# A change to a kernel

A Trainium2 kernel in raw Bass. Each change is traced through the code before it is run; then its result is given, and at the end why.

## The inputs

From the reference program:

~~~python
D_MODEL = 1024
BATCH = 1
SEQ = 512
DEPTH = 2
GRID_W = 64
CTX_LEN = 256
N_Q_HEADS = 8
N_KV_HEADS = 2
GQA_GROUP = N_Q_HEADS // N_KV_HEADS
HEAD_DIM = 128
ATTN_WIDTH = N_Q_HEADS * HEAD_DIM
KV_WIDTH = N_KV_HEADS * HEAD_DIM
ROPE_THETA = 10000.0
ROPE_FREQS = HEAD_DIM // 4
Q_BLOCK = 128
ATTN_SCALE = 1.0 / math.sqrt(HEAD_DIM)
GMLP_WIDTH = D_MODEL
GMLP_GROUPS = 4
GMLP_GROUP_DIM = GMLP_WIDTH // GMLP_GROUPS
CHUNK = 128
CONV_WIDTH = D_MODEL
CONV_KERNEL = 31
CONV_PAD = CONV_KERNEL // 2
N_BRANCHES = 3
D_FF = 4 * D_MODEL
EPS = 1e-6
Q_OFF = 0
K_OFF = Q_OFF + ATTN_WIDTH
V_OFF = K_OFF + KV_WIDTH
GU_OFF = V_OFF + KV_WIDTH
GV_OFF = GU_OFF + GMLP_WIDTH
CG_OFF = GV_OFF + GMLP_WIDTH
GATE_OFF = CG_OFF + 2 * CONV_WIDTH
IN_COLS = GATE_OFF + N_BRANCHES * D_MODEL
DEPTH_2 = 1
HEAD_DIM_2 = 64
GDN_HEADS = 6
GDN_CONV = 4
GDN_CHUNK = 64
GDN_WIDTH = GDN_HEADS * HEAD_DIM_2
NSA_HEADS = 6
NSA_KV_HEADS = 2
NSA_GROUP = NSA_HEADS // NSA_KV_HEADS
CMP_LEN = 32
WINDOW = 512
def setup_inputs(seed=0):
    out = dict(first_inputs(seed))
    for name, value in second_inputs(seed + 1).items():
        if name != "x":
            out[name + "_2"] = value
    return out
def setup_inputs(seed=0):
    import zlib
    import numpy as np
    out = dict(_drawn_inputs(seed))
    spreads = {}
    factors = {'ctx': 4.208,
     'q_norm_g': 8.0,
     'k_norm_g': 8.0,
     'conv_b': 7.147,
     'conv_norm_b': 8.0,
     'norm_mix_2': 5.479,
     'gdn_norm_2': 8.0,
     'nsa_q_norm_2': 8.0,
     'nsa_k_norm_2': 8.0,
     'cmp_pos_2': 6.276,
     'norm_ffn_2': 4.411}
    for name, (base, spread) in spreads.items():
        noise = np.random.default_rng([zlib.crc32(name.encode()), seed]).standard_normal(out[name].shape)
        drawn = base * np.exp(spread * noise) if base else spread * noise
        out[name] = __import__('jax').numpy.asarray(drawn.astype(out[name].dtype))
    for name, factor in factors.items():
        out[name] = (out[name] * factor).astype(out[name].dtype)
    return out
~~~

## The kernel

This version passes the check below. Parts that the changes do not touch are left out, as marked.

~~~python
from contextlib import ExitStack
import numpy as np
import concourse.bass as bass
from concourse import mybir
F32 = mybir.dt.float32
ALU = mybir.AluOpType
ACT = mybir.ActivationFunctionType
AX = mybir.AxisListType
P = 128
DM = 1024
KT = DM // P
TOK, CTX = 512, 256
NALL = TOK + CTX
MT, CT = TOK // P, CTX // P
AT = MT + CT
DEPTH = 2
HEADS, KVH, HD = 8, 2, 128
# ... lines 18 to 25 left out
    def __init__(self, sem, per_run, base=0):
        self.sem, self.per_run, self.base = sem, per_run, base
    def at(self, run, n):
        return self.sem, self.base + sum(self.per_run[:run]) + n
class Chain:
    def __init__(self, engine, sem):
        self.engine, self.sem, self.n, self.turn, self.per_turn = engine, sem, 0, 0, 0
    def link(self, instruction):
        instruction.then_inc(self.sem, 1)
        self.n += 1
        self.engine.wait_ge(self.sem, self.n + self.turn)
    def note(self, instruction):
        instruction.then_inc(self.sem, 1)
        self.n += 1
    def meet(self, back=0):
        self.engine.wait_ge(self.sem, self.n - back + self.turn)
    def enter(self, i, steps):
        self.turn, self.entry, self.steps = i * steps, self.n, steps
    def leave(self, turns):
        assert self.n - self.entry == self.steps, (self.n - self.entry, self.steps)
        self.turn, self.n = 0, self.entry + turns * self.steps
def build_program(nc, t, out):
    ctx = ExitStack()
    with ctx:
# ... lines 50 to 53 left out
        def signal(name, *per_run, after=None):
            if after is not None:
                return Signal(after.sem, per_run, after.base + sum(after.per_run))
            return Signal(semaphore(name), per_run)
# ... lines 58 to 74 left out
        cstate = sbuf("cstate", [P, 384])
# ... lines 76 to 82 left out
        psum = ctx.enter_context(nc.psum_tensor("psum", [P, 8 * 512], F32))
        mods = nc.dram_tensor("mods", (DEPTH, 2, 6 * DM), F32, kind="Internal").ap()
        def bank(b, n=512, at=0):
            return psum[:, b * 512 + at:b * 512 + at + n]
# ... lines 87 to 176 left out
        BR = [KT] * (3 * DEPTH)
        s_bg_ps = signal("bg_ps", *BR)
        s_bg_sb = signal("bg_sb", *BR)
        s_bo_ps = signal("bo_ps", *BR)
        s_bo_sb = signal("bo_sb", *BR)
# ... lines 182 to 249 left out
        def mlp_pe(pe, take, run):
# ... lines 251 to 254 left out
            for kind, e in MLP_BLOCKS:
# ... lines 256 to 261 left out
                for q, g in enumerate(units_of[kind, e]):
                    a, b, c, d = mlp_set(g)
                    if kind == "up":
                        lo, hi = slice(q * P, q * P + P), slice(256 + q * P, 256 + q * P + P)
# ... lines 266 to 272 left out
                    else:
                        lo, hi = slice(q * P, q * P + P), slice(half + q * P, half + q * P + P)
# ... lines 275 to 307 left out
        def mlp_act(fn, act, ch, run, add_pair=None, norm_pair=None):
# ... lines 309 to 311 left out
            for kind, e in MLP_BLOCKS:
                for q, g in enumerate(units_of[kind, e]):
# ... lines 314 to 323 left out
                    if kind == "up":
                        h = group(n, e)
                        act.wait_ge(*s_pr_out.at(run, g + 1))
                        ch.note(fn(h[:, q, :], h[:, q, :], ACT.Relu))
                        ch.note(fn(h[:, 2 + q, :], h[:, 2 + q, :], ACT.Relu))
                        ch.meet(back=1)
                        fn(h[:, q, :], h[:, q, :], ACT.Square)
                        ch.meet()
# ... lines 332 to 338 left out
        def mlp_dve(dve, ch, run, into, early=None, before_last=None, add_pair=None, norm_pair=None):
# ... lines 340 to 343 left out
            def up_sums(e):
# ... lines 345 to 349 left out
                ch.note(tt(a21, a11, a21, ALU.subtract))
# ... lines 351 to 363 left out
            def down_sums(e):
# ... lines 365 to 369 left out
                ch.note(tt(b12, b22, b12, ALU.subtract))
                ch.link(tt(t_[:, 1, :, :], b22, t_[:, 0, :, :], ALU.subtract))
                tt(t_[:, 2, :, :], t_[:, 1, :, :], b21, ALU.subtract).then_inc(s_w2_t.sem, 1)
            def group_sums(e):
# ... lines 374 to 379 left out
                ch.note(tt(a21, a11, a21, ALU.subtract))
# ... lines 381 to 401 left out
            def down_unit(e, q, g):
# ... lines 403 to 408 left out
                if not fresh:
                    ch.note(tt(y12, y12, p5, ALU.add))
                    ch.note(tt(y11, y11, p1, ALU.add))
                    ch.note(tt(y22, y22, p5, ALU.add))
                dve.wait_ge(*s_pr_ps.at(run, 7 * g + 3))
                tt(u2, p1, bank(b), ALU.add).then_inc(s_pr_mid.sem, 1)
                if not fresh:
                    dve.wait_ge(*s_pr_ps.at(run, 7 * g + 4))
                    ch.note(tt(y21, y21, bank(d), ALU.subtract))
# ... lines 418 to 461 left out
        def cols(w, c0, r0=0):
            v = w[r0:r0 + DM, :].rearrange("(t p) n -> p t n", p=P)
            return lambda i: v[:, :, bass.ds(c0 + i * COLS, COLS)]
        CH2 = 64
        NCH = TOK // CH2
        H2, D2, KV2 = 6, 64, 2
        QKV = 3 * H2 * D2
# ... lines 469 to 471 left out
        PJ_END = MT * PJW
        XW = TOK + CTAPS - 1
        NSAH = 6
        assert TOK // 64 <= 16, "every selection block is among the top 16, so selection keeps them all"
        assert TOK <= 512, "the window covers every earlier token"
        KEYS = 32
        hflat = ht[:, :, :].rearrange("p a b -> p (a b)")
# ... lines 479 to 484 left out
        conv_in = rc[:, PJ_END:PJ_END + 9 * XW].rearrange("p (c n) -> p c n", c=9)
        conv_out = ra[:, 0:9 * TOK].rearrange("p (c n) -> p c n", c=9)
        pj = rc[:, 0:PJ_END].rearrange("p (t n) -> p t n", t=MT)
# ... lines 488 to 495 stand in the diff
        lt, qkt = by_unit(rc[:, PJ_END:PJ_END + 3072]), by_unit(rc[:, PJ_END + 3072:PJ_END + 6144])
        lm = by_unit(kvflat)
        bt = by_unit(ktflat, 4)
        MASKS = ("prefix", "far", "near", "pair", "pair_t", "l2", "l4", "l8", "l16", "l32", "same", "first", "last")
        mask = {m: xtail[:, i * P:(i + 1) * P] for i, m in enumerate(MASKS)}
        levels = xtail[:, 5 * P:10 * P].rearrange("p (m n) -> p m n", m=5)
# ... lines 502 to 508 stand in the diff
        cmask = gflat[:, 128:256].rearrange("p (t n) -> p t n", t=MT)
        PAIRS = NSAH // 2
        hT = hflat[:, 0:9 * TOK].rearrange("p (g n) -> p g n", g=9)
        kcd = kvflat[:, 0:4 * TOK].rearrange("p (g n) -> p g n", g=4)
# ... lines 513 to 538 left out
        s_cv_ps = signal("cv_ps", 9, after=s_att_s)
        s_cv_sb = signal("cv_sb", 9, after=s_att_e)
        s_pj_ps = signal("pj_ps", 16, after=s_att_t)
        s_pj_sb = signal("pj_sb", 16, after=s_att_pt)
        s_cv_done = signal("cv_done", 9, after=s_att_p)
        s_cv_act = signal("cv_act", 9, after=s_att_sb)
        s_tm_ps = signal("tm_ps", 9, after=s_att_o)
        s_tm_sb = signal("tm_sb", 9, after=s_bg_sb)
# ... lines 547 to 554 stand in the diff
        s_lt_ps = signal("lt_ps", 8, after=s_sv_ps)
        s_lt_sb = signal("lt_sb", 8)
        s_x0 = signal("x0", 8)
        s_bt = signal("bt", 40)
        s_p1_ps = signal("p1_ps", 40)
# ... lines 560 to 570 stand in the diff
        s_s_up = signal("s_up", 9)
        s_par3 = signal("par3", 16 * 3)
        s_nt_ps = signal("nt_ps", 13)
        s_nt_sb = signal("nt_sb", 13)
# ... lines 575 to 588 left out
        s_nsa_sq = signal("nsa_sq", 1, after=s_pads)
        s_nsa_q = signal("nsa_q", 1, after=s_nsa_sq)
        s_nsa_rt = signal("nsa_rt", 1, after=s_ws_ready)
        s_cdup = signal("cdup", 1, after=s_nsa_rt)
        s_nsa_ss = signal("nsa_ss", 1, after=s_qkv_roped)
        s_nsa_rs = signal("nsa_rs", 1, after=s_nsa_ss)
# ... lines 595 to 608 left out
        def bc(ap, n):
            return ap.unsqueeze(2).to_broadcast([ap.shape[0], ap.shape[1], n])
        def rep(ap, r):
            return ap.unsqueeze(1).to_broadcast([ap.shape[0], r, ap.shape[1]])
        def by_head(ap):
            return ap.rearrange("p (h d) -> p h d", d=D2)
# ... lines 615 to 628 left out
        def second_pool(pool, ch, load):
# ... lines 630 to 650 left out
            last.then_inc(s_nsa_sq.sem, 1)
            pool.wait_ge(*s_nsa_rs.at(0, 1))
            for off, h, gain, at in NORMED:
                for i in range(MT):
# ... lines 655 to 661 stand in the diff
                for br, (off, h, gain, at) in enumerate(NORMED[1:]):
                    k_ = twice(by_head(pj[:, i, off:off + 2 * D2]))
                    g_ = rows2[:, gain:gain + D2].unsqueeze(1).unsqueeze(1).to_broadcast([P, 2, 2, D2])
                    last = pool.tensor_tensor(kdup[:, i, br, :].rearrange("p (h e d) -> p h e d", h=2, e=2), k_, g_,
# ... lines 666 to 668 left out
            pool.wait_ge(*s_s_up.at(0, NCH + 1))
# ... lines 670 to 673 left out
        def second_act(act, ch, fn, root, norm_root, norm_out):
# ... lines 675 to 688 left out
            for c in range(9):
                act.wait_ge(*s_tm_ps.at(0, c + 1))
                fn(qkv2[:, :, c * P:(c + 1) * P], bank(4 + c % 4).rearrange("p (t n) -> p t n", t=MT)).then_inc(s_tm_sb.sem, 1)
            act.wait_ge(*s_sm_dve.at(0, 1))
            fn(small[:, EY, :], small[:, AB, :], ACT.Exp, scale=-1.0).then_inc(s_sm_act.sem, 1)
            fn(rows2[:, R_AL:R_AL + 6], rows2[:, R_AL:R_AL + 6], ACT.Exp).then_inc(s_sm_act.sem, 1)
            fn(small[:, BETA, :].rearrange("p (t h) -> p t h", t=MT), pj[:, :, O_B:O_B + 6], ACT.Sigmoid).then_inc(s_sm_act.sem, 1)
            act.wait_ge(*s_sm_dve.at(0, 2))
            fn(small[:, LN_, :], small[:, UU, :], ACT.Ln).then_inc(s_sm_act.sem, 1)
            act.wait_ge(*s_sm_dve.at(0, 4))
            fn(small[:, EGC, :], small[:, GC, :], ACT.Exp)
            fn(small[:, EKD, :], small[:, KD, :], ACT.Exp)
            fn(glast[:, :, :], glast[:, :, :], ACT.Exp).then_inc(s_sm_act.sem, 1)
            act.wait_ge(*s_sm_dve.at(0, 5))
# ... lines 703 to 711 stand in the diff
                act.wait_ge(*s_dec_ps.at(0, u + 1))
                for h in range(3):
                    at = 6 * i + h0 + h
                    fn(lm[:, u, h, :], bank(4 * (u % 2), P, h * P), ACT.Exp, scale=-1.0,
                       bias=small[:, GC, at:at + 1])
                    last = fn(qkt[:, u, h, :], bank(4 * (u % 2) + 1, P, h * P), ACT.Exp,
                              bias=small[:, NGC, at:at + 1])
                last.then_inc(s_dec_sb.sem, 1)
            for u in range(8):
                act.wait_ge(*s_lt_ps.at(0, u + 1))
# ... lines 722 to 745 stand in the diff
                dst = kcd[:, g, :] if g < 4 else hT[:, g - 4, :]
                fn(dst, bank(g % 4), ACT.Copy, scale=D2 ** -0.5 if 4 <= g < 7 else 1.0).then_inc(s_nt_sb.sem, 1)
            fn(pj[:, :, O_GATE:O_GATE + 18], pj[:, :, O_GATE:O_GATE + 18], ACT.Sigmoid).then_inc(s_sm_act.sem, 1)
            for i in range(MT):
# ... lines 750 to 804 left out
        def second_pe(pe, take, turn, norm_turn, product, token_major):
            M = ((0, TOK),)
# ... lines 807 to 812 left out
            for c in range(9):
# ... lines 814 to 818 left out
                if c == 1:
                    pe.wait_ge(*s_par2.at(0, 16 * 13))
                    for a in range(9):
                        turn(bank(5, CTAPS, CTAPS * a), rb[0:CTAPS, a * P:(a + 1) * P])
                    for j in range(2):
                        turn(bank(5, 1, 52 + j), rb[0:1, 2176 + j * P:2176 + (j + 1) * P])
                    turn(bank(6, 64), rb[0:64, 2432:2560]).then_inc(s_col2_ps.sem, 1)
# ... lines 826 to 828 left out
            for c in range(9):
# ... lines 830 to 834 left out
                for i in range(MT):
                    last = turn(bank(4 + c % 4, P, i * P), conv_out[:, c, i * P:(i + 1) * P])
                last.then_inc(s_tm_ps.sem, 1)
            pe.wait_ge(*s_sm_dve.at(0, 3))
            pe.wait_ge(*s_cv_sb.at(0, 9))
            for k, m in enumerate(("prefix", "same", "first", "last")):
                last = pe.matmul(bank(0, 24, 24 * k), mask[m], small[:, G, :], start=True, stop=True)
            last.then_inc(s_gs_ps.sem, 1)
# ... lines 843 to 856 stand in the diff
                if u >= 2:
                    pe.wait_ge(*s_lq.at(0, u - 1))
                for h in range(3):
                    at = 6 * i + h0 + h
                    gb = small[:, G, at:at + 1].to_broadcast([P, P])
# ... lines 862 to 870 stand in the diff
            for u in range(8):
                for h in range(3):
                    last = turn(bank(u, P, h * P), lm[:, u, h, :])
                last.then_inc(s_lt_ps.sem, 1)
# ... lines 875 to 883 stand in the diff
                    if u >= 2:
                        pe.wait_ge(*s_p1_sb.at(0, 8 * level + u - 1))
                    for h in range(3):
                        last = pe.matmul(bank(u % 2, P, h * P), bt[:, u % 4, h, :], xi[:, u, h, :],
# ... lines 888 to 891 left out
                for u in range(8):
# ... lines 893 to 897 left out
                    for h in range(3):
                        pe.matmul(bank(2 + u % 3, P, h * P), xit[:, u, h, :], lm[:, u, h, :], start=True, stop=True)
                        last = pe.matmul(bank(5 + u % 3, P, h * P), lm[:, u, h, :], xit[:, u, h, :],
                                         start=True, stop=True)
                    last.then_inc(s_xx_ps.sem, 1)
# ... lines 903 to 941 stand in the diff
            pe.wait_ge(*s_cdup.at(0, 1))
            for g in range(13):
                if g == 4:
# ... lines 945 to 947 left out
                for i in range(MT):
                    last = turn(bank(g % 4, P, i * P), heads_slab(g, i))
# ... lines 950 to 958 left out
            for k in range(2):
                last = turn(bank(5, P, P * k), hidc[:, k * P:(k + 1) * P])
# ... lines 961 to 971 left out
            for g in range(PAIRS):
                last = turn(bank(7, 32, 32 * g), ckd[:, D2 * g:D2 * g + P])
# ... lines 974 to 976 left out
            for i in range(MT):
                for g in range(PAIRS):
                    for e in range(2):
                        r = slice(D2 * e, D2 * e + D2)
# ... lines 981 to 984 left out
            for i in range(MT):
                for g in range(PAIRS):
                    for e in range(2):
                        m = 2 * (PAIRS * i + g) + e
                        last = turn(bank(m // 4, P, (m % 4) * P)[0:32, :], csc5[:, e, i, g, :])
            last.then_inc(s_ct_ps.sem, 1)
            def scores(u):
# ... lines 992 to 995 left out
                for e in range(2):
                    r = slice(D2 * e, D2 * e + D2)
# ... lines 998 to 1020 left out
            for u in range(NUNITS):
# ... lines 1022 to 1026 left out
                for e in range(2):
                    for k in range(nsa[u][0] + 1):
                        last = turn(bank(4 + e, P, k * P), nprobs[u % 3][:, e, k * P:(k + 1) * P])
# ... lines 1030 to 1044 left out
            for g in range(4):
                r = slice(D2 * (g % 2), D2 * (g % 2) + D2)
# ... lines 1047 to 1049 left out
            for k in range(3):
                for i in range(MT):
                    last = turn(bank(k, P, i * P), pj[:, i, k * P:(k + 1) * P])
# ... lines 1053 to 1056 left out
            token_major(s_xw_ps, 0, s_x_mid_part, 4, MT, ycm, (),
                        after=lambda g: norm_turn(5, g - 6, xn_b) if g >= 6 else None)
# ... lines 1059 to 1061 left out
        def second_dve(dve, ch, norm_row, norm_out):
            tt, ts, stt = dve.tensor_tensor, dve.tensor_scalar, dve.scalar_tensor_tensor
            def sm(r):
                return small[:, r, :]
            def th(ap):
                return ap.rearrange("p (t h) -> p t h", t=MT)
            def copy(dst, src_):
                return dve.tensor_copy(dst, src_)
# ... lines 1070 to 1072 left out
            ch.note(copy(vflat[:, 0:36], bank(5, 36)))
            ch.note(copy(vflat[:, 36:38], bank(5, 2, 52)))
            copy(vflat[:, 64:128], bank(6, 64)).then_inc(s_col2_sb.sem, 1)
            dve.wait_ge(*s_col2_sb.at(0, 1))
            ch.link(dve.memset(conv_in[:, :, 0:CTAPS - 1], 0.0))
            for c in range(9):
                dve.wait_ge(*s_cv_sb.at(0, c + 1))
                w_ = lambda k: vflat[:, CTAPS * c + k:CTAPS * c + k + 1]
                ch.link(ts(conv_out[:, c, :], conv_in[:, c, 0:TOK], w_(0), None, ALU.mult))
                for k in range(1, CTAPS):
                    step = stt(conv_out[:, c, :], conv_in[:, c, k:k + TOK], w_(k), conv_out[:, c, :],
# ... lines 1084 to 1088 left out
            stt(sm(AB), sm(XA), -1.0, sm(XA), op0=ALU.mult, op1=ALU.max).then_inc(s_sm_dve.sem, 1)
# ... lines 1090 to 1093 left out
            ch.note(stt(sm(EY), sm(UU), 1.0, sm(EY), op0=ALU.subtract, op1=ALU.subtract))
# ... lines 1095 to 1097 left out
            ch.link(stt(sm(LN_), sm(XA), 0.0, sm(LN_), op0=ALU.max, op1=ALU.add))
# ... lines 1099 to 1101 left out
            ch.note(copy(sm(GC), bank(0, 24)))
            ch.note(ts(sm(NGC), bank(0, 24), -1.0, None, ALU.mult))
            ch.link(copy(glast[:, :, :], bank(0, 48, 48).rearrange("p (a n) -> p a n", a=2)))
            tt(sm(KD), bank(0, 24, 24), sm(GC), ALU.subtract).then_inc(s_sm_dve.sem, 1)
            dve.wait_ge(*s_tm_sb.at(0, 9))
            for i in range(MT):
                sq = ra[:, 768 * i:768 * (i + 1)]
                ch.link(tt(sq, qkv2[:, i, 0:768], qkv2[:, i, 0:768], ALU.mult))
                last = dve.tensor_reduce(ss[:, SQ + 12 * i:SQ + 12 * i + 12], by_head(sq), AX.X, ALU.add)
                ch.note(last) if i < MT - 1 else last.then_inc(s_sm_dve.sem, 1)
            dve.wait_ge(*s_sm_act.at(0, 6))
            ch.link(dve.reciprocal(rstd[:, SQ:SQ + 48], ss[:, SQ:SQ + 48]))
            for i in range(MT):
                q_ = rstd[:, SQ + 12 * i:SQ + 12 * i + 6]
                ch.link(ts(q_, q_, D2 ** -0.5, None, ALU.mult))
                last = tt(by_head(qkv2[:, i, 0:768]), by_head(qkv2[:, i, 0:768]),
                          bc(rstd[:, SQ + 12 * i:SQ + 12 * i + 12], D2), ALU.mult)
                ch.link(last) if i < MT - 1 else last.then_inc(s_qk2.sem, 1)
            dve.wait_ge(*s_qk2.at(0, 1))
            for i in range(MT):
                a = slice(6 * i, 6 * i + 6)
                ch.link(tt(by_head(kbe[:, i, :]), by_head(qkv2[:, i, 384:768]), bc(small[:, BETA, a], D2), ALU.mult))
                ch.link(tt(by_head(kbe[:, i, :]), by_head(kbe[:, i, :]), bc(small[:, EGC, a], D2), ALU.mult))
                last = tt(by_head(qkv2[:, i, 768:1152]), by_head(qkv2[:, i, 768:1152]), bc(small[:, BETA, a], D2),
                          ALU.mult)
                ch.note(last) if i < MT - 1 else last.then_inc(s_vb2.sem, 1)
            for u in range(8):
                i, h0 = u // 2, 3 * (u % 2)
                dve.wait_ge(*s_dec_sb.at(0, u + 1))
                for h in range(3):
                    at = 6 * i + h0 + h
                    ch.note(stt(lm[:, u, h, :], bank(4 * (u % 2) + 2, P, h * P), small[:, BETA, at:at + 1],
# ... lines 1134 to 1140 stand in the diff
            last.then_inc(s_qd2.sem, 1)
            dve.wait_ge(*s_nsa_sq.at(0, 1))
            dve.tensor_reduce(nss.rearrange("p (t h) -> p t h", t=MT), nsq.rearrange("p t (h d) -> p t h d", d=D2),
                              AX.X, ALU.add).then_inc(s_nsa_ss.sem, 1)
            dve.wait_ge(*s_lq.at(0, 8))
            for u in range(8):
                dve.wait_ge(*s_lt_sb.at(0, u + 1))
                ch.note(tt(xit[:, u, :, :], lt[:, u, :, :], rep(mask["pair_t"], 3), ALU.mult))
                ch.link(tt(xi[:, u, :, :], lm[:, u, :, :], rep(mask["pair"], 3), ALU.mult))
                ch.note(tt(xit[:, u, :, :], rep(ident[:, :], 3), xit[:, u, :, :], ALU.subtract))
# ... lines 1151 to 1153 left out
            with dve.Fori(0, 5) as level:
# ... lines 1155 to 1161 left out
                for u in range(8):
# ... lines 1163 to 1167 left out
                    tt(xit[:, u, :, :], xit[:, u, :, :], bank(5 + u % 3, 384).rearrange("p (h n) -> p h n", h=3),
                           ALU.subtract).then_inc(s_xx_sb.sem, 1)
                dve.wait_ge(*s_xx_sb.at(0, 8 * level + 8))
            dve.wait_ge(*s_p1_ps.at(0, 40))
            for i in range(MT):
                last = tt(by_head(kdec[:, i, :]), by_head(qkv2[:, i, 384:768]), bc(small[:, EKD, 6 * i:6 * i + 6], D2),
                          ALU.mult)
# ... lines 1175 to 1198 stand in the diff
                dve.wait_ge(*s_nt_sb.at(0, 2 + 2 * s))
                for par in range(2):
                    r = slice(D2 * par, D2 * par + D2)
                    z = kcd[r, 2 * s:2 * s + 2, :].rearrange("p h (r b) -> p b h r", b=16)
                    for a in range(2):
                        at = 64 + 32 * s + 16 * a + par
                        for h in range(2):
                            last = tt(kp[r, s, 8 * a:8 * a + 8, h, 0:KEYS - 1], z[:, par::2, h, a:a + KEYS - 1],
                                      bc(vflat[r, at:at + 15:2], KEYS - 1), ALU.add)
                last.then_inc(s_kp.sem, 1)
            dve.wait_ge(*s_oi_sb.at(0, NCH))
            for i in range(MT):
                sq = qkv2[:, i, 384:768]
                ch.link(tt(sq, qkv2[:, i, 0:384], qkv2[:, i, 0:384], ALU.mult))
                last = dve.tensor_reduce(ss[:, SQ + 6 * i:SQ + 6 * i + 6], by_head(sq), AX.X, ALU.add)
                ch.note(last) if i < MT - 1 else last.then_inc(s_sm_dve.sem, 1)
            dve.wait_ge(*s_sm_act.at(0, 9))
            ch.link(dve.reciprocal(rstd[:, SQ:SQ + 24], ss[:, SQ:SQ + 24]))
            for i in range(MT):
                o_ = by_head(qkv2[:, i, 0:384])
                ch.link(tt(o_, o_, bc(rstd[:, SQ + 6 * i:SQ + 6 * i + 6], D2), ALU.mult))
                ch.link(tt(o_, o_, rep(rows2[:, R_GN:R_GN + D2], 6), ALU.mult))
                last = tt(pj[:, i, O_Z:O_Z + 384], pj[:, i, O_Z:O_Z + 384], qkv2[:, i, 0:384], ALU.mult)
                ch.note(last) if i < MT - 1 else last.then_inc(s_sm_dve.sem, 1)
            dve.wait_ge(*s_hct_ps.at(0, 1))
            copy(hidT[:, :, :], bank(5, 256).rearrange("p (k n) -> p k n", k=2)).then_inc(s_hct_sb.sem, 1)
            dve.wait_ge(*s_ck_ps.at(0, 1))
            ch.link(copy(ck[:, :, :], bank(6, 256)[0:32, :].rearrange("p (j d) -> p j d", j=4)))
            ch.link(tt(ctmp.rearrange("p (j d) -> p j d", j=2), ck[:, 0:2, :], ck[:, 0:2, :], ALU.mult))
            dve.tensor_reduce(ss[0:32, SY:SY + 2], by_head(ctmp), AX.X, ALU.add).then_inc(s_sm_dve.sem, 1)
            dve.wait_ge(*s_sm_act.at(0, 10))
            ch.link(dve.reciprocal(rstd[0:32, SY:SY + 2], ss[0:32, SY:SY + 2]))
            ch.link(tt(ck[:, 0:2, :], ck[:, 0:2, :], bc(rstd[0:32, SY:SY + 2], D2), ALU.mult))
# ... lines 1232 to 1236 left out
            copy(ckT[:, :, :], bank(7, 96).rearrange("p (g n) -> p g n", g=3)).then_inc(s_ckt_sb.sem, 1)
# ... lines 1238 to 1245 left out
            tt(sc, sc, bc(rstd[:, SQ + 24:SQ + 48], KEYS), ALU.subtract).then_inc(s_cs_mx.sem, 1)
# ... lines 1247 to 1250 left out
            for e in range(2):
                c_ = rstd[:, SQ + 12 * e:SQ + 12 * e + 12].rearrange("p (i g) -> p i g", i=MT)
                ch.note(tt(c_, c_, gate_of[:, e, 0, :, :], ALU.mult))
                for i in range(MT):
                    ch.note(tt(csc5[:, e, i, :, :], csc5[:, e, i, :, :], rep(cmask[:, i, :], PAIRS), ALU.mult))
            ch.meet()
            tt(sc, sc, bc(rstd[:, SQ:SQ + 24], KEYS), ALU.mult).then_inc(s_cs_p.sem, 1)
# ... lines 1258 to 1305 left out
        def _(sp):
            loaded = [0]
            def fetch(src, freed, width=COLS, sixteen=False, four=False):
# ... lines 1309 to 1312 left out
                dst = ring[:, slot, :, 0:width]
                if sixteen:
                    dst = ring[:, slot, :, :].rearrange("p a b -> p (a b)").rearrange("p (t n) -> p t n", t=16)
                if four:
                    dst = down_block(slot)
                sp.dma_start(dst, src).then_inc(wl[slot], 16)
# ... lines 1319 to 1328 left out
            for l in range(DEPTH):
# ... lines 1330 to 1352 left out
                for b, (gi, wo) in enumerate(((1, "w_gmlp_o"), (0, "w_attn_o"))):
                    for c in range(2):
                        fetch(cols(w, GATE_OFF + gi * DM)(c), gate_free)
                        fetch(cols(t[wo][l], 0)(c), out_free)
                        gate_free, out_free = s_bg_ps.at(3 * l + b, 4 * c + 4), s_bo_ps.at(3 * l + b, 4 * c + 4)
                fetch(cols(w, GATE_OFF + 2 * DM)(0), gate_free)
                fetch(cols(w, GATE_OFF + 2 * DM)(1), out_free)
                for c in range(2):
                    fetch(cols(t["w_conv_o"][l], 0)(c), s_bg_ps.at(3 * l + 2, 4 * c + 4))
# ... lines 1362 to 1380 left out
        def _(pool):
            ch = Chain(pool, chain_sem["pool"])
            def load(dst, src, name):
                pool.dma_start(dst, src).then_inc(name.sem, 16)
# ... lines 1385 to 1410 left out
            for l in range(DEPTH):
# ... lines 1412 to 1437 left out
                for b in range(3):
                    run = 3 * l + b
                    for j in range(KT):
                        pool.wait_ge(*s_bo_sb.at(run, j + 1))
# ... lines 1442 to 1474 left out
        def _(act):
            ch = Chain(act, chain_sem["act"])
            def fn(out_, in_, f=ACT.Copy, **kw):
                return act.activation(out_, in_, f, **kw)
# ... lines 1479 to 1495 left out
            def drain(name, l, out_name, out_of, base, f, after=None):
# ... lines 1497 to 1503 left out
            def attention(l):
# ... lines 1505 to 1513 left out
                heads = [u for u in range(len(us)) if us[u][4]]
                def head(o):
                    h, col = us[heads[o]][0:2]
# ... lines 1517 to 1548 left out
            def gates_out(l, b, j):
                run = 3 * l + b
                act.wait_ge(*s_bg_ps.at(run, j + 1))
# ... lines 1552 to 1565 left out
            for l in range(DEPTH):
# ... lines 1567 to 1601 left out
                for h in range(HEADS + KVH):
                    act.wait_ge(*s_qk_ps.at(l, h + 1))
                    dst = q_cm[:, h, :] if h < HEADS else kt[:, h - HEADS, :]
# ... lines 1605 to 1611 left out
                drain(s_cgb_ps, l, s_cgb_sb, lambda j, v, a, m: conv_slot(j + 1, PAD + v * (TOK + 2 * PAD), m),
                      4, ACT.Sigmoid)
                for b in range(3):
                    run = 3 * l + b
                    for c in range(2):
# ... lines 1617 to 1629 left out
                        for j in range(4 * c, 4 * c + 4):
# ... lines 1631 to 1637 left out
                            last.then_inc(s_bo_sb.sem, 1)
# ... lines 1639 to 1664 left out
        def _(pe):
# ... lines 1666 to 1671 left out
            def turn(out_, in_):
                k = in_.shape[0]
                return pe.transpose(out_, in_, ident[0:k, 0:k])
# ... lines 1675 to 1740 left out
            def attention(l):
                us = units(l)
                heads = [u for u in range(len(us)) if us[u][4]]
                def scores(u):
                    h, col, _, tiles, _ = us[u]
# ... lines 1746 to 1757 left out
                def head(u):
                    h, col, _, tiles, _ = us[u]
# ... lines 1760 to 1788 left out
            for l in range(DEPTH):
# ... lines 1790 to 1819 left out
                for b in range(2):
                    token_major(s_qkv_ps, l, s_qkv_sb, b * n, n, ht, [s_cols_ready.at(l, 1)] if b == 0 else (),
                                after=qkv_late)
# ... lines 1823 to 1826 left out
                channel_major(s_gu_ps, l, s_gu_sb, 2, 0, ht, l, [s_vec_sb.at(0, 1)] if l else (),
                              after=(lambda j: late(LATE0 + j)) if l == 0 else None)
# ... lines 1829 to 1860 left out
                for b, rhs in enumerate((u_cm, q_cm, u_cm)):
# ... lines 1862 to 1870 left out
                    for c in range(2):
                        if b == 2 and c:
                            pass
                        elif b == 2:
                            channel_major(s_bg_ps, run, s_bg_sb, 1, 4, ht, l, [s_bg_sb.at(run - 1, KT), s_mean_sb.at(l, 1)])
                            slot = take()
                            for j in range(4, KT):
# ... lines 1878 to 1880 left out
                                product(4 + 2 * (j % 2), slot, j % 4, ht, streams(l)).then_inc(s_bg_ps.sem, 1)
# ... lines 1882 to 1906 left out
                pe.wait_ge(*s_bo_sb.at(3 * l + 2, KT))
                token_major(s_y_ps, l, s_y_sb, n, n, acc, (),
                            after=lambda g: norm_turn(2 * l + 1, g - n - 2, y_tm) if g >= n + 2 else None)
# ... lines 1910 to 1914 left out
        def _(dve):
            ch = Chain(dve, chain_sem["dve"])
            tt, ts, stt = dve.tensor_tensor, dve.tensor_scalar, dve.scalar_tensor_tensor
# ... lines 1918 to 1961 left out
            def normalise_heads(l):
# ... lines 1963 to 1967 left out
                for u, (b, i) in enumerate(tiles):
                    heads = 4 if b < 2 else KVH
# ... lines 1970 to 1982 left out
                    def halves(ap):
# ... lines 1984 to 1993 left out
            def convolve(l):
                n = TOK if NT[l] == MT else GW - 2 * PAD
                halves = ((0, n // 2), (n // 2, n - n // 2))
# ... lines 1997 to 2049 left out
            for l in range(DEPTH):
# ... lines 2051 to 2072 left out
                for b in range(3):
                    for i in range(n if b < 2 else AT):
                        dve.wait_ge(*s_qkv_sb.at(l, g + 1))
                        heads = 4 if b < 2 else KVH
# ... lines 2077 to 2162 left out
    same = i // 64 == j // 64
# ... lines 2164 to 2199 left out
~~~

## The check

Each version is built for the chip and then run in the instruction-level simulator with its race detector on. The run must end, and the outputs must be finite and agree with the reference within bounds. A version can fail by a data race, a semaphore race, a deadlock, NaN or inf, wrong values, a read of memory that it has not written, or a refusal by the build. The simulator fills memory that was never written with NaN and refuses most reads of bytes that still belong to an earlier tile.

## Change 1, to the kernel above

~~~diff
--- before.py
+++ after.py
@@ -488,8 +488,11 @@
         qkv2 = rb[:, 0:MT * QKV].rearrange("p (t n) -> p t n", t=MT)
         kbe = rb[:, MT * QKV:MT * QKV + 1536].rearrange("p (t n) -> p t n", t=MT)
         kdec = ktflat.rearrange("p (t n) -> p t n", t=MT)
-        qT = hflat[0:D2, 0:3072].rearrange("p (h n) -> p h n", h=H2)
-        kT = hflat[0:D2, 3072:6144].rearrange("p (h n) -> p h n", h=H2)
+        HP = H2 // 2
+        qT = hflat[:, 0:HP * TOK].rearrange("p (g n) -> p g n", g=HP)
+        kT = hflat[:, HP * TOK:2 * HP * TOK].rearrange("p (g n) -> p g n", g=HP)
+        def one_head(ap, h, i):
+            return ap[D2 * (h % 2):D2 * (h % 2) + D2, h // 2, i * P:(i + 1) * P]
         def by_unit(ap, n=8):
             return ap.rearrange("p (u h n) -> p u h n", u=n, h=3)
         xi, xit = by_unit(ra[:, 0:3072]), by_unit(ra[:, 3072:6144])
@@ -502,7 +505,7 @@
         NSM = 12
         small = xtail[:, 13 * P:13 * P + NSM * 24].rearrange("p (r n) -> p r n", r=NSM)
         XA, AB, EY, UU, G, GC, NGC, KD, EGC, EKD, LN_, BETA = range(NSM)
-        state = cstate[0:D2, :]
+        state = cstate[:, :].rearrange("p (g d) -> p g d", g=HP)
         glast = sbuf("glast", [P, 2, 24])
         R_AL, R_DT, R_GN, R_QN, R_KN, R_CM = 0, 6, 16, 80, 144, 336
         cneg = gflat[:, 0:128].rearrange("p (t n) -> p t n", t=MT)
@@ -547,8 +550,8 @@
         s_sm_dve = signal("sm_dve", 16)
         s_sm_act = signal("sm_act", 16)
         s_gs_ps = signal("gs_ps", 1)
-        s_h2_ps = signal("h2_ps", 18, after=s_bg_ps)
-        s_h2_sb = signal("h2_sb", 18, after=s_bo_sb)
+        s_h2_ps = signal("h2_ps", 9, after=s_bg_ps)
+        s_h2_sb = signal("h2_sb", 9, after=s_bo_sb)
         s_dec_ps = signal("dec_ps", 8, after=s_bo_ps)
         s_dec_sb = signal("dec_sb", 8)
         s_lq = signal("lq", 8, after=s_att_mx)
@@ -560,11 +563,13 @@
         s_p1_sb = signal("p1_sb", 40)
         s_xx_ps = signal("xx_ps", 40)
         s_xx_sb = signal("xx_sb", 40)
-        s_wu_ps = signal("wu_ps", 8)
-        s_w_sb = signal("w_sb", 8)
-        s_u_sb = signal("u_sb", 8)
+        s_wu_ps = signal("wu_ps", MT)
+        s_w_sb = signal("w_sb", MT)
+        s_u_sb = signal("u_sb", MT)
         s_vs_ps = signal("vs_ps", 8)
         s_vn = signal("vn", 8)
+        s_qs_ps = signal("qs_ps", 8)
+        s_kv_ps = signal("kv_ps", 8)
         s_o2_ps = signal("o2_ps", 8)
         s_o2_sb = signal("o2_sb", 8)
         s_oi_sb = signal("oi_sb", 8)
@@ -655,7 +660,7 @@
                     p_ = by_head(pj[:, i, off:off + h * D2])
                     last = pool.tensor_tensor(p_, p_, bc(nrs[:, 10 * i + at:10 * i + at + h], D2), ALU.mult)
             ch.link(last)
-            pool.wait_ge(*s_wu_ps.at(0, 8))
+            pool.wait_ge(*s_wu_ps.at(0, MT))
             for i in range(MT):
                 q_ = by_head(pj[:, i, O_Q:O_Q + 384])
                 pool.tensor_tensor(q_, q_, rep(rows2[:, R_QN:R_QN + D2], 6), ALU.mult)
@@ -703,9 +708,8 @@
             fn(ss[:, SQ:SQ + 48], ss[:, SQ:SQ + 48], ACT.Sqrt, bias=eps[:, 0:1]).then_inc(s_sm_act.sem, 1)
             def heads_out(g):
                 act.wait_ge(*s_h2_ps.at(0, g + 1))
-                dst = (qT, kT, qT)[g // 6][:, g % 6, :]
-                fn(dst, bank(g % 4)[0:D2, :]).then_inc(s_h2_sb.sem, 1)
-            for g in range(12):
+                fn((qT, kT, qT)[g // HP][:, g % HP, :], bank(g % 4)).then_inc(s_h2_sb.sem, 1)
+            for g in range(2 * HP):
                 heads_out(g)
             for u in range(8):
                 i, h0 = u // 2, 3 * (u % 2)
@@ -722,24 +726,23 @@
                 fn(lt[:, u, :, :], bank(u, 384).rearrange("p (h n) -> p h n", h=3)).then_inc(s_lt_sb.sem, 1)
             act.wait_ge(*s_nsa_ss.at(0, 1))
             fn(nss, nss, ACT.Sqrt, scale=1.0 / D2, bias=eps[:, 0:1]).then_inc(s_nsa_rt.sem, 1)
-            for g in range(12, 18):
+            for g in range(2 * HP, 3 * HP):
                 heads_out(g)
             with act.Fori(0, 5) as level:
                 for u in range(8):
                     act.wait_ge(*s_p1_ps.at(0, 8 * level + u + 1))
                     fn(lm[:, u, :, :], bank(u % 2, 384).rearrange("p (h n) -> p h n", h=3)).then_inc(s_p1_sb.sem, 1)
-            for u in range(8):
-                i, h0 = u // 2, 3 * (u % 2)
-                act.wait_ge(*s_wu_ps.at(0, u + 1))
-                fn(kT[:, h0:h0 + 3, i * P:(i + 1) * P],
-                       bank(2 * (u % 2), 384)[0:D2, :].rearrange("p (h n) -> p h n", h=3)).then_inc(s_w_sb.sem, 1)
+            for i in range(MT):
+                act.wait_ge(*s_wu_ps.at(0, i + 1))
+                fn(kT[:, :, i * P:(i + 1) * P],
+                   bank(2 * (i % 2), 384).rearrange("p (g n) -> p g n", g=HP)).then_inc(s_w_sb.sem, 1)
             for i in range(MT):
                 last = fn(cdup[:, i, :].rearrange("p (h e d) -> p h e d", h=4, e=2),
                           twice(by_head(pj[:, i, O_KV:O_KV + 4 * D2])))
             last.then_inc(s_cdup.sem, 1)
             for c in range(NCH):
                 i, r = c // 2, slice(CH2 * (c % 2), CH2 * (c % 2) + CH2)
-                act.wait_ge(*s_o2_ps.at(0, c + 1))
+                act.wait_ge(*s_qs_ps.at(0, c + 1))
                 fn(qkv2[r, i, 0:384], bank(1 + c % 2, 384)[r, :]).then_inc(s_o2_sb.sem, 1)
             for g in range(13):
                 act.wait_ge(*s_nt_ps.at(0, g + 1))
@@ -843,14 +846,14 @@
             def heads_cm(g):
                 if g >= 4:
                     pe.wait_ge(*s_h2_sb.at(0, g - 3))
-                at = (0, 384, 0)[g // 6] + (g % 6) * D2
+                at = (0, 384, 0)[g // HP] + (g % HP) * P
                 for i in range(MT):
-                    last = turn(bank(g % 4, P, i * P)[0:D2, :], qkv2[:, i, at:at + D2])
+                    last = turn(bank(g % 4, P, i * P), qkv2[:, i, at:at + P])
                 last.then_inc(s_h2_ps.sem, 1)
             pe.wait_ge(*s_qk2.at(0, 1))
-            for g in range(12):
+            for g in range(2 * HP):
                 heads_cm(g)
-            pe.wait_ge(*s_h2_sb.at(0, 12))
+            pe.wait_ge(*s_h2_sb.at(0, 2 * HP))
             pe.wait_ge(*s_tm_sb.at(0, 9))
             for u in range(8):
                 i, h0, b0 = u // 2, 3 * (u % 2), 4 * (u % 2)
@@ -862,9 +865,9 @@
                     for b, m in ((0, "far"), (1, "near")):
                         pe.matmul(bank(b0 + b, P, h * P), gb, mask["prefix"], start=True, stop=False)
                         pe.matmul(bank(b0 + b, P, h * P), ident[:, :], mask[m], start=False, stop=True)
-                    k_ = kT[:, h0 + h, i * P:(i + 1) * P]
+                    k_ = one_head(kT, h0 + h, i)
                     pe.matmul(bank(b0 + 2, P, h * P), k_, k_, start=True, stop=True)
-                    last = pe.matmul(bank(b0 + 3, P, h * P), k_, qT[:, h0 + h, i * P:(i + 1) * P],
+                    last = pe.matmul(bank(b0 + 3, P, h * P), k_, one_head(qT, h0 + h, i),
                                      start=True, stop=True)
                 last.then_inc(s_dec_ps.sem, 1)
             pe.wait_ge(*s_lq.at(0, 8))
@@ -875,9 +878,9 @@
             pe.wait_ge(*s_qd2.at(0, 1))
             pe.wait_ge(*s_x0.at(0, 8))
             pe.wait_ge(*s_lt_sb.at(0, 8))
-            for g in range(12, 18):
+            for g in range(2 * HP, 3 * HP):
                 heads_cm(g)
-            pe.wait_ge(*s_h2_sb.at(0, 18))
+            pe.wait_ge(*s_h2_sb.at(0, 3 * HP))
             with pe.Fori(0, 5) as level:
                 def first(u):
                     pe.wait_ge(*s_bt.at(0, 8 * level + u + 1))
@@ -903,39 +906,40 @@
                 pe.wait_ge(*s_xx_sb.at(0, 8 * level + 8))
             pe.wait_ge(*s_xx_sb.at(0, 40))
             pe.wait_ge(*s_vb2.at(0, 1))
-            for u in range(8):
-                i, h0 = u // 2, 3 * (u % 2)
-                if u >= 2:
-                    pe.wait_ge(*s_w_sb.at(0, u - 1))
-                    pe.wait_ge(*s_u_sb.at(0, u - 1))
-                for h in range(3):
-                    at = (h0 + h) * D2
-                    pe.matmul(bank(2 * (u % 2), P, h * P)[0:D2, :], kbe[:, i, at:at + D2], xit[:, u, h, :],
-                              start=True, stop=True)
-                    last = pe.matmul(bank(2 * (u % 2) + 1, D2, h * D2), xit[:, u, h, :],
+            for i in range(MT):
+                if i >= 2:
+                    pe.wait_ge(*s_w_sb.at(0, i - 1))
+                    pe.wait_ge(*s_u_sb.at(0, i - 1))
+                for h in range(H2):
+                    at, u = h * D2, 2 * i + h // 3
+                    pe.matmul(bank(2 * (i % 2), P, h // 2 * P)[D2 * (h % 2):D2 * (h % 2) + D2, :],
+                              kbe[:, i, at:at + D2], xit[:, u, h % 3, :], start=True, stop=True)
+                    last = pe.matmul(bank(2 * (i % 2) + 1, D2, at), xit[:, u, h % 3, :],
                                      qkv2[:, i, 768 + at:768 + at + D2], start=True, stop=True)
                 last.then_inc(s_wu_ps.sem, 1)
-            pe.wait_ge(*s_w_sb.at(0, 8))
-            pe.wait_ge(*s_u_sb.at(0, 8))
+            pe.wait_ge(*s_w_sb.at(0, MT))
+            pe.wait_ge(*s_u_sb.at(0, MT))
             for c in range(NCH):
                 i, r0 = c // 2, CH2 * (c % 2)
                 r, col = slice(r0, r0 + CH2), slice(c * CH2, (c + 1) * CH2)
                 pe.wait_ge(*s_s_up.at(0, c + 1))
-                for h in range(H2):
-                    last = pe.matmul(bank(0, D2, h * D2)[r, :], kT[:, h, col], state[:, h * D2:(h + 1) * D2],
-                                     start=True, stop=True)
+                for g in range(HP):
+                    last = pe.matmul(bank(0, P, g * P)[r, :], kT[:, g, col], state[:, g, :], start=True, stop=True)
                 last.then_inc(s_vs_ps.sem, 1)
-                pe.wait_ge(*s_vn.at(0, c + 1))
                 if c >= 2:
                     pe.wait_ge(*s_oi_sb.at(0, c - 1))
+                for g in range(HP):
+                    last = pe.matmul(bank(1 + c % 2, P, g * P)[r, :], qT[:, g, col], state[:, g, :],
+                                     start=True, stop=True)
+                last.then_inc(s_qs_ps.sem, 1)
+                pe.wait_ge(*s_vn.at(0, c + 1))
+                for g in range(HP):
+                    last = pe.matmul(bank(3, P, g * P), kdec[r, i, g * P:(g + 1) * P],
+                                     qkv2[r, i, 768 + g * P:768 + (g + 1) * P], start=True, stop=True)
+                last.then_inc(s_kv_ps.sem, 1)
                 for h in range(H2):
-                    vn = qkv2[r, i, 768 + h * D2:768 + (h + 1) * D2]
-                    pe.matmul(bank(3, D2, h * D2)[0:D2, :], kdec[r, i, h * D2:(h + 1) * D2], vn,
-                              start=True, stop=True)
-                    pe.matmul(bank(1 + c % 2, D2, h * D2)[r, :], qT[:, h, col], state[:, h * D2:(h + 1) * D2],
-                              start=True, stop=True)
-                    last = pe.matmul(bank(4 + c % 2, D2, h * D2)[r, :], qkt[r, 2 * i + h // 3, h % 3, r0:r0 + CH2], vn,
-                                     start=True, stop=True)
+                    last = pe.matmul(bank(4 + c % 2, D2, h * D2)[r, :], qkt[r, 2 * i + h // 3, h % 3, r0:r0 + CH2],
+                                     qkv2[r, i, 768 + h * D2:768 + (h + 1) * D2], start=True, stop=True)
                 last.then_inc(s_o2_ps.sem, 1)
             pe.wait_ge(*s_oi_sb.at(0, NCH))
             pe.wait_ge(*s_s_up.at(0, NCH + 1))
@@ -1134,7 +1138,7 @@
                                 lm[:, u, h, :], op0=ALU.mult, op1=ALU.mult))
                 three = bank(4 * (u % 2) + 3, 384).rearrange("p (h n) -> p h n", h=3)
                 tt(qkt[:, u, :, :], three, qkt[:, u, :, :], ALU.mult).then_inc(s_lq.sem, 1)
-            dve.wait_ge(*s_h2_ps.at(0, 12))
+            dve.wait_ge(*s_h2_ps.at(0, 2 * HP))
             for i in range(MT):
                 q_ = by_head(qkv2[:, i, 0:384])
                 last = tt(q_, q_, bc(small[:, EGC, 6 * i:6 * i + 6], D2), ALU.mult)
@@ -1175,24 +1179,30 @@
             ch.link(last)
             dve.wait_ge(*s_nsa_rt.at(0, 1))
             dve.reciprocal(nrs, nss).then_inc(s_nsa_rs.sem, 1)
-            for u in range(8):
-                i, h0 = u // 2, 3 * (u % 2)
-                dve.wait_ge(*s_wu_ps.at(0, u + 1))
-                copy(qkv2[:, i, 768 + h0 * D2:768 + (h0 + 3) * D2], bank(2 * (u % 2) + 1, 192)).then_inc(s_u_sb.sem, 1)
-            dve.wait_ge(*s_u_sb.at(0, 8))
-            dve.memset(state[:, :], 0.0).then_inc(s_s_up.sem, 1)
+            for i in range(MT):
+                dve.wait_ge(*s_wu_ps.at(0, i + 1))
+                copy(qkv2[:, i, 768:1152], bank(2 * (i % 2) + 1, 384)).then_inc(s_u_sb.sem, 1)
+            dve.wait_ge(*s_u_sb.at(0, MT))
+            dve.memset(cstate[:, :], 0.0).then_inc(s_s_up.sem, 1)
             for c in range(NCH):
                 i, r0 = c // 2, CH2 * (c % 2)
                 r = slice(r0, r0 + CH2)
                 dve.wait_ge(*s_vs_ps.at(0, c + 1))
                 v_ = qkv2[r, i, 768:1152]
                 tt(v_, v_, bank(0, 384)[r, :], ALU.subtract).then_inc(s_vn.sem, 1)
+                dve.wait_ge(*s_qs_ps.at(0, c + 1))
+                dve.wait_ge(*s_s_up.at(0, c + 1))
+                halves = [(slice(D2 * e, D2 * e + D2), slice(6 * i + e, 6 * i + 6, 2)) for e in range(2)]
+                for q, heads in halves:
+                    ch.note(tt(state[q, :, q], state[q, :, q], bc(glast[q, c % 2, heads], D2), ALU.mult))
+                dve.wait_ge(*s_kv_ps.at(0, c + 1))
+                ch.meet()
+                for q, heads in halves:
+                    last = tt(state[q, :, q], state[q, :, q], bank(3, 384).rearrange("p (g d) -> p g d", g=HP)[q, :, q],
+                              ALU.add)
+                last.then_inc(s_s_up.sem, 1)
+                dve.wait_ge(*s_o2_sb.at(0, c + 1))
                 dve.wait_ge(*s_o2_ps.at(0, c + 1))
-                dve.wait_ge(*s_s_up.at(0, c + 1))
-                ch.link(tt(by_head(state[:, :]), by_head(state[:, :]),
-                           bc(glast[0:D2, c % 2, 6 * i:6 * i + 6], D2), ALU.mult))
-                tt(state[:, :], state[:, :], bank(3, 384)[0:D2, :], ALU.add).then_inc(s_s_up.sem, 1)
-                dve.wait_ge(*s_o2_sb.at(0, c + 1))
                 tt(qkv2[r, i, 0:384], qkv2[r, i, 0:384], bank(4 + c % 2, 384)[r, :], ALU.add).then_inc(s_oi_sb.sem, 1)
             ch.link(dve.memset(ra[:, 0:2048].rearrange("p (r n) -> p r n", n=KEYS)[:, :, KEYS - 1:KEYS], 0.0))
             for s in range(2):
~~~

### Trace

1. The hunks, in order.
 - Views: `qT`, `kT` go from 64 partitions × 3072 columns to 128 × 1536 of `hflat`, two heads per group; `one_head` is new.
 - `state` becomes all of `cstate`, as [128, 3, 128].
 - Signals: `h2_*` 18→9, `wu_ps`, `w_sb`, `u_sb` 8→4, new `qs_ps`, `kv_ps` of 8.
 - Pool: wait on `s_wu_ps` 8→4.
 - ACT: transpose drains, W drain per token tile, scan drain gated by `s_qs_ps`.
 - PE: transposes by pairs, decay operands, W/U per tile, rewritten scan on banks 0-5.
 - DVE: `h2_ps` wait 12→6, U copies per tile, memset of `cstate`, rewritten scan update.

2. Geometry of the pairs. `HP` = 3, TOK = 512, so `qT` is columns 0:1536 and `kT` 1536:3072. Head h lies at partitions 64·(h%2), group h//2. Transposing `qkv2[:, i, at:at+P]` with `at` = 384 + 128·(g%3) for keys puts head 2g's 64 columns on partitions 0-63 and head 2g+1's on 64-127. `one_head(kT, 5, i)` takes partitions 64-127, group 2. The layouts agree.

3. Transpose handshake. g=0..5 use banks 0,1,2,3,0,1. g=4 waits `h2_sb` 1 and g=5 waits 2, hence banks 0 and 1 are drained first. The decay part waits 6 before writing banks 0-3. g=6..8 use banks 2,3,0: g=6 waits 3, and `s_lt_sb` 8 has freed every bank. There are nine increments for a signal of nine; any signal based after it takes its base from the sum. The rewrite of `qT` by ACT waits `h2_ps` 7. PE matmuls complete in program order, as the Trainium skill's TensorE page states, so the old reads of `qT` by the decay products are over.

4. Query scaling on DVE. `dve.wait_ge(*s_h2_ps.at(0, 2 * HP))` is 6, meaning all q and k transposes. Scaling of `qkv2[:, i, 0:384]` cannot disturb them. PE then waits `s_qd2` before g=6, whose `at` is 0.

5. Decay products now have K=64 at row 0 or row 64. Could two row tiles write bank b0+2 together? Head h writes b0+2 and b0+3; four matmuls with all 128 rows, to b0 and b0+1, stand before the next head's product on the other row half. The PSUM page warns about simultaneous writes from different row tiles. The full-array matmuls need both row halves and stand in the in-order stream between them. Both operands start on the same partition, as row tiling asks.

6. W and U. For i=0, h=0 goes to bank 0 partitions 0-63 columns 0:128, h=1 to partitions 64-127 of the same columns, and h=5 to partitions 64-127 columns 256:384. `u` = 2i + h//3 with `h % 3` selects the right inverse. U goes to bank 1 columns 64h, 384 in all. Every matmul has `start=True` and disjoint output, so clearing written-bits loses no sum. i=2 waits `w_sb` 1 and `u_sb` 1, i=3 waits 2; the scan waits 4 of each. The in-place U copy to `qkv2[:, i, 768:1152]` waits `wu_ps` i+1, after all six heads read the old values. The W drain writes [128, 3, 128] into the same grouped `kT` layout. The pool wait of 4 matches four increments.

7. State initialisation. Does the full-depth product mix the two heads? The 128×128 block has head 2g at rows and columns 0:64 and head 2g+1 at 64:128. `dve.memset(cstate[:, :], 0.0)` zeroes the corners. Updates touch only `state[q, :, q]`, the diagonal. So `kT[:, g, col]` against `state[:, g, :]` gives columns 0:64 from head 2g alone and 64:128 from the other. Zero times a finite, written partition adds zero; all 128 partitions of `kT` and `qT` are filled.

8. Decay factors on new partitions. `glast` is now read on partitions 64-127 too. `copy(glast[:, :, :], bank(0, 48, 48)...)` writes all 128, and the Exp covers all. Whether columns 64-127 of the masks `first` and `last` equal the lower ones is in left-out lines; the full-width tile and matmul suit a broadcast total. `slice(6*i+e, 6*i+6, 2)` gives heads e, e+2, e+4, shape [64,3], broadcast to [64,3,64], matching `state[q, :, q]`. SBUF inputs and output start in one quadrant.

9. Scan, c=0. PE passes `s_s_up` 1, writes bank 0, raises `vs_ps`, writes bank 1, raises `qs_ps`, waits `vn` 1. DVE takes `vs_ps` 1, subtracts, raises `vn`. It waits `qs_ps` 1, so both state reads are done, scales two halves under `ch.note`, waits `kv_ps` 1 and meets the chain. The add reads bank 3, raises `s_s_up` to 2. PE issues KV and then bank 4. ACT needs only `qs_ps`; DVE then needs `o2_sb`, `o2_ps`. No cycle appears.

10. Only the second half's add increments. Is the first half visible? The PSUM page calls VectorE's queue strict FIFO; the Vector page says the DRAIN alone does not secure a read after write. Readers here wait on the later add's completion, and PE and the next DVE scaling both wait `s_s_up`. The later operation ends after the earlier, so its increment covers both halves.

11. Bank reuse at c=3. Bank 0: `s_s_up` 4 follows DVE's subtraction for c=2. Bank 2: last used at c=1; PE waits `oi_sb` 2, and that addition waited `o2_sb` 2, so ACT's read is over. Bank 3: the c=2 add precedes `vn` 4. Bank 5: `oi_sb` 2 again. At c=7 `s_s_up` ends at 9 = NCH+1, which PE and the pool await. DVE on bank 3 beside PE on bank 4 or 5 is no collision.

12. KV content. `kdec[r, i, 128 columns]` by V's 128 columns writes [128,128]; the add takes only diagonal blocks, the right heads. V reads follow `vn`; the next chunk's subtraction uses other rows or another tile. ACT overwrites `qkv2[r, i, 0:384]` long after the g=6..8 transposes read it.

13. Resources. SBUF does not grow. `qs_ps` and `kv_ps` add two semaphores; the existing total stands in left-out lines, so it cannot be held against the limit. Other users of `cstate` or the upper `hflat` partitions are unprinted as well; the later `hT` write follows PE's scan.

14. The riskiest new access is the DVE scaling of `state` while PE may read it for the query product; `dve.wait_ge(*s_qs_ps.at(0, c + 1))` closes it. No printed line gives a failure. The remaining doubt lies in the semaphore total and mask columns, and the forecast is a pass.

Verdict before the run: it passes the check (chance of passing: 84 in 100).

### Result

The version failed with a data race.

~~~text
PsumBankConflict: PSUM bank conflict (core 0): PE WRITE(psum) and the earlier PE WRITE(psum) both use PSUM bank 2, partitions 0-31, and nothing orders them: the earlier instruction is PE instruction #5413 and engine PE is only synchronized with PE instructions through #5408. PSUM collision: two Tensor Engine matmuls from different row tiles (stationary operands at SBUF partitions 0 and 64, tiling mode 64x128) write the same PSUM bank quadrant (partitions 0-127 and 0-127) without ordering. The PE array runs different row tiles of one tiling mode concurrently; on trn2 this is NRT error 1004 (PSUM_COLLISION) at 4 or more fp32 columns per matmul and silently wrong sums at 1-2 columns.
Prior Instruction I-10183 :  PE Matmult out=[dt.float32@psum_set+1024:[[4096, 128], [1, 128]]] in=[dt.float32@sb_ht_set+1536:[[6144, 64], [1, 128]], dt.float32@sb_ht_set+1536:[[6144, 64], [1, 128]]] start_tensor_calc=True stop_tensor_calc=True tile_size=(64, 128) tile_position=(0, 0) 
Current Instruction I-10189 :  PE Matmult out=[dt.float32@psum_set+1152:[[4096, 128], [1, 128]]] in=[dt.float32@sb_ht_set+394752:[[6144, 64], [1, 128]], dt.float32@sb_ht_set+394752:[[6144, 64], [1, 128]]] start_tensor_calc=True stop_tensor_calc=True tile_size=(64, 128) tile_position=(64, 0) 
~~~

## Trying a fix

Both writes are key products of u=0. I-10183 writes psum column 1024, bank 2 column 0, from `ht` offset 1536, head 0 on partition 0. I-10189 writes column 1152 of bank 2; its offset 394752 is 64·6144 + 1536, head 1 on partition 64. `one_head` therefore alternates row tiles inside banks `b0 + 2` and `b0 + 3`. Step 5 took the four full-array matmuls between for an ordering, but PE is synchronized only through #5408. The query products in `b0 + 3` repeat the slip. Here each row tile needs its own bank, or a completion wait or an explicit drain between them. One bank holds four 128-column blocks, exactly both products of local heads 0 and 2, so head 1 can have the other bank without a new semaphore. DVE must follow. In the scan, banks 4 and 5 keep one row half each, and bank 3 changes half only after DVE's handshake.

~~~diff
--- before.py
+++ after.py
@@ -867,6 +867,6 @@
                         pe.matmul(bank(b0 + b, P, h * P), ident[:, :], mask[m], start=False, stop=True)
                     k_ = one_head(kT, h0 + h, i)
-                    pe.matmul(bank(b0 + 2, P, h * P), k_, k_, start=True, stop=True)
-                    last = pe.matmul(bank(b0 + 3, P, h * P), k_, one_head(qT, h0 + h, i),
+                    pe.matmul(bank(b0 + 2 + h % 2, P, h // 2 * 2 * P), k_, k_, start=True, stop=True)
+                    last = pe.matmul(bank(b0 + 2 + h % 2, P, h // 2 * 2 * P + P), k_, one_head(qT, h0 + h, i),
                                      start=True, stop=True)
                 last.then_inc(s_dec_ps.sem, 1)
@@ -1135,8 +1135,9 @@
                 for h in range(3):
                     at = 6 * i + h0 + h
-                    ch.note(stt(lm[:, u, h, :], bank(4 * (u % 2) + 2, P, h * P), small[:, BETA, at:at + 1],
+                    ch.note(stt(lm[:, u, h, :], bank(4 * (u % 2) + 2 + h % 2, P, h // 2 * 2 * P), small[:, BETA, at:at + 1],
                                 lm[:, u, h, :], op0=ALU.mult, op1=ALU.mult))
-                three = bank(4 * (u % 2) + 3, 384).rearrange("p (h n) -> p h n", h=3)
-                tt(qkt[:, u, :, :], three, qkt[:, u, :, :], ALU.mult).then_inc(s_lq.sem, 1)
+                outer = bank(4 * (u % 2) + 2).rearrange("p (h n) -> p h n", h=2)[:, :, P:2 * P]
+                tt(qkt[:, u, 0:3:2, :], outer, qkt[:, u, 0:3:2, :], ALU.mult)
+                tt(qkt[:, u, 1, :], bank(4 * (u % 2) + 3, P, P), qkt[:, u, 1, :], ALU.mult).then_inc(s_lq.sem, 1)
             dve.wait_ge(*s_h2_ps.at(0, 2 * HP))
             for i in range(MT):
~~~

Within a unit, local heads 0 and 2 share a row tile and a bank, and head 1 has the other; reuse at u+2 still waits `s_lq`. The last block ends at column 512, the end of the bank. The new risk is the split DVE multiply: its first half has no increment, but the second half's comes later in the same queue. Left-out mask lines and the scan, not yet reached, may hide another fault; a pass is likelier. Chance of passing: 80 in 100.

The patched version passed the check.

The run confirms that giving each row tile its own bank ends the conflict and that the rest of the change passes; the patched version was not run on a chip. The patch cures the fault: in the decay products two row tiles no longer share a bank, and no wait was added. It gives up only the single DVE multiply of `qkt` per unit, now two. The two hunks were not run apart.

## Why change 1 failed

The rule is in the message and on the Trainium skill's PSUM page: different row tiles cannot access one bank at the same time, and software has to synchronise them. Disjoint columns do not help, as both writes cover the same quadrants. Before the change every head's keys lay at `hflat[0:D2, ...]`, one row tile.

On a chip, simultaneous writes of this kind give error 1004. Whether these two overlap on a chip across four full-array matmuls was not run; in-order start and completion does not exclude overlap.

The trace in hindsight. Step 5 went wrong. It asked the right question about bank b0+2, then closed it with "The full-array matmuls need both row halves and stand in the in-order stream between them." That matmuls to other banks order two row tiles was an inference. The TensorE page describes tiles running concurrently even though matmuls start and complete in program order.

Listing stationary start partition and bank per head would have shown it: partitions 0, 64, 0 at banks 2 and 3 for u=0, and 64, 0, 64 at banks 6 and 7 for u=1, with no semaphore wait between heads. Step 14 then omitted this place from its remaining doubts. Its "No printed line gives a failure." was false, since the printed lines of the decay products give this one. In the scan, bank 3 also changes row half from chunk to chunk, but `pe.wait_ge(*s_s_up.at(0, c + 1))` lies between. The patched version leaves that order as it was.

To carry over. When a layout change puts matmul operands on different row tiles, list each such matmul's stationary start partition with its output bank and quadrants. Where different row tiles of one tiling mode write the same bank and quadrant, require a semaphore wait or an explicit drain between them or move one to another bank or quadrant; intervening matmuls to other banks did not count here.
